# A change to a kernel

A Trainium2 kernel in raw Bass. Each change is traced through the code before it is run; then its result is given, and at the end why.

## The inputs

From the reference program:

~~~python
D_MODEL = 1024
BATCH = 1
SEQ = 1024
DEPTH = 1
D_MIX = D_MODEL
D_CONV = D_MIX // 2
N_CONV_HEADS = 8
CONV_WIDTH = 31
D_POOL = D_MIX - D_CONV
POOL_WINDOWS = (2, 4, 8, 16)
N_POOL_GROUPS = len(POOL_WINDOWS)
POOL_GROUP_DIM = D_POOL // N_POOL_GROUPS
D_IN = 2 * D_CONV + D_POOL
D_FF = 2816
FFN_CONV_WIDTH = 3
EPS = 1e-6
kernel_name = "hybrid_conformer_pool_convffn_block"
_drawn_inputs = setup_inputs
def setup_inputs(seed: int = 0) -> dict:
    key = jax.random.key(seed)
    ks = jax.random.split(key, 17)
    f32 = jnp.float32
    L = DEPTH
    def nrm(k, shape, scale):
        return jax.random.normal(k, shape, f32) * scale
    return {
        "x": jax.random.normal(ks[0], (BATCH, SEQ, D_MODEL), f32),
        "norm_mix_g": 1.0 + nrm(ks[1], (L, D_MODEL), 0.05),
        "w_in": nrm(ks[2], (L, D_MODEL, D_IN), D_MODEL ** -0.5),
        "conv_a_w": nrm(ks[3], (L, CONV_WIDTH, D_CONV), CONV_WIDTH ** -0.5),
        "conv_a_b": nrm(ks[4], (L, D_CONV), 0.02),
        "ln_a_g": 1.0 + nrm(ks[5], (L, D_CONV), 0.05),
        "ln_a_b": nrm(ks[6], (L, D_CONV), 0.02),
        "pool_w": nrm(ks[7], (L, N_POOL_GROUPS, POOL_GROUP_DIM, POOL_GROUP_DIM), POOL_GROUP_DIM ** -0.5),
        "pool_scale": 1.0 + nrm(ks[8], (L, D_POOL), 0.1),
        "w_out": nrm(ks[9], (L, D_MIX, D_MODEL), D_MIX ** -0.5),
        "norm_ffn_g": 1.0 + nrm(ks[10], (L, D_MODEL), 0.05),
        "w_up": nrm(ks[11], (L, D_MODEL, 2 * D_FF), D_MODEL ** -0.5),
        "conv_f_w": nrm(ks[12], (L, FFN_CONV_WIDTH, D_FF), FFN_CONV_WIDTH ** -0.5),
        "conv_f_b": nrm(ks[13], (L, D_FF), 0.02),
        "w_down": nrm(ks[14], (L, D_FF, D_MODEL), D_FF ** -0.5),
        "norm_final_g": 1.0 + nrm(ks[15], (D_MODEL,), 0.05),
    }
def setup_inputs(seed=0):
    import zlib
    import numpy as np
    out = dict(_drawn_inputs(seed))
    spreads = {}
    factors = {'conv_a_b': 3.925, 'ln_a_b': 7.258, 'conv_f_b': 6.64}
    for name, (base, spread) in spreads.items():
        noise = np.random.default_rng([zlib.crc32(name.encode()), seed]).standard_normal(out[name].shape)
        drawn = base * np.exp(spread * noise) if base else spread * noise
        out[name] = __import__('jax').numpy.asarray(drawn.astype(out[name].dtype))
    for name, factor in factors.items():
        out[name] = (out[name] * factor).astype(out[name].dtype)
    return out
~~~

## The kernel

This version passes the check below. Parts that the changes do not touch are left out, as marked.

~~~python
from contextlib import ExitStack
import concourse.bass as bass
from concourse import mybir
P = 128
BANK = 512
F32 = mybir.dt.float32
F32R = mybir.dt.float32r
ALU = mybir.AluOpType
ACT = mybir.ActivationFunctionType
def hybrid_block(nc, x, norm_mix_g, w_in, conv_a_w, conv_a_b, ln_a_g, ln_a_b, pool_w, pool_scale,
                 w_out, norm_ffn_g, w_up, conv_f_w, conv_f_b, w_down, norm_final_g, out):
    _, SEQ, D = x.shape
    DEPTH, TAPS, D_CONV = conv_a_w.shape
    GROUPS, GDIM = pool_w.shape[1:3]
# ... lines 15 to 19 left out
    TT = SEQ // P
    HALF = SEQ // 2
    HT = TT // 2
    CT = D_CONV // P
# ... lines 24 to 26 left out
    assert DEPTH == 1 and SEQ == D == 2 * BANK and GDIM == P and GROUPS == CT == 4
# ... lines 28 to 30 left out
    w_in_v = w_in[0].rearrange("(k p) n -> p k n", p=P)
    w_out_v = w_out[0].rearrange("(k p) n -> p k n", p=P)
    w_up_v = w_up[0].rearrange("(k p) n -> p k n", p=P)
    w_down_v = w_down[0].rearrange("(k p) n -> p k n", p=P)
    pool_w_v = pool_w[0].rearrange("g c d -> c g d")
    counter = [0]
# ... lines 37 to 52 stand in the diff
    J_CONST = J["const",]
    J_T1, J_OUT, J_T2 = ([J[kind, m] for m in range(TT)] for kind in ("t1", "out", "t2"))
    J_IN = [J["in", n] for n in range(2 * CT + GROUPS)]
    J_POOL = [J["pool", n] for n in range(GROUPS)]
    J_LN, J_BACK = ([[J[kind, h, b] for b in range(2)] for h in range(2)] for kind in ("ln", "back"))
    F_SLOT = 1
# ... lines 59 to 73 left out
    W_SLOT = (0, 1, 2, 0, 1, 2, 0, 1, 2, 3)
    def ffn_slot(kind, i):
        return 0 if isinstance(i, int) and i == CHUNKS - 1 and kind == "d" else "gvd".index(kind)
    POOL_UNITS = 3
    def half_count(q, t):
        return 2 * t + q + 1 if q < 2 else 2 * q + t + 1
    HI0, LO0 = 2 * U_FFN, 2 * (U_FFN - POOL_UNITS)
# ... lines 81 to 87 left out
    with ExitStack() as ctx:
        def sb(name, shape, dt=F32):
            return ctx.enter_context(nc.sbuf_tensor(name, shape, dt))
        def sem(name):
            return ctx.enter_context(nc.semaphore(name))
        ROWS = TAPS + 4
        BIAS, LN_G, LN_B, SCALE = range(TAPS, ROWS)
        x_sb = sb("x_sb", [P, TT, D])
        act_hi = sb("act_hi", [P, KT, SEQ], F32R)
# ... lines 97 to 101 left out
        z_sb = sb("z_sb", [P, 2, SEQ])
# ... lines 103 to 105 left out
        chan = sb("chan", [P, CT, ROWS])
# ... lines 107 to 118 left out
        with nc.sbuf_tensor("pw_hi", [P, GROUPS, P], F32R) as pw_hi:
            with nc.sbuf_tensor("pw_lo", [P, GROUPS, P], F32R) as pw_lo:
                pass
        gain = sb("gain", [P, D])
        with nc.sbuf_tensor("conv", [P, 2, CT, HALF], F32) as conv:
            with nc.sbuf_tensor("tokens", [P, GROUPS, SEQ], F32) as tokens:
                pass
            with nc.sbuf_tensor("w_hi3", [P, 2 * D], F32R) as w_hi3:
                with nc.sbuf_tensor("w_lo3", [P, 2 * D], F32R) as w_lo3:
# ... lines 128 to 134 left out
        pw_raw = conv[:, 1, 0, :].rearrange("p (g d) -> p g d", g=GROUPS)
        u = x_sb[:, HT:TT, :]
        slot = [ctx.enter_context(nc.psum_tensor(f"slot{s}", [P, 2 * BANK], F32)) for s in range(4)]
        def slot_of(n):
            return slot[SLOT[n]]
# ... lines 140 to 147 left out
        pe_done = sem("pe_done")
        chan_ready = sem("chan_ready")
        hi_done = sem("hi_done")
        lo_done = sem("lo_done")
# ... lines 152 to 157 left out
        act_hi_done = sem("act_hi_done")
# ... lines 159 to 161 left out
        u_half_done = sem("u_half_done")
        sig_done = sem("sig_done")
        u_done = sem("u_done")
        first_tap_done = sem("first_tap_done")
        product_done = sem("product_done")
        light_step = sem("light_step")
        conv_step = sem("conv_step")
        conv_done = [sem(f"conv_done{h}") for h in range(2)]
# ... lines 170 to 172 left out
        d_step = sem("d_step")
# ... lines 174 to 179 left out
        gate_one = sem("gate_one")
        gate_taps = sem("gate_taps")
        gate_silu = sem("gate_silu")
        gated = sem("gated")
        gv_hi_done = sem("gv_hi_done")
        gv_lo_done = sem("gv_lo_done")
# ... lines 186 to 202 stand in the diff
        read |= {J_T1[m]: (act_lo_done, DONE["t1", m]) for m in range(TT)}
        for j in range(CT):
            read[J_IN[2 * j]] = (u_done, j + 1)
            read[J_IN[2 * j + 1]] = (sig_done, j + 1)
            read[J_IN[2 * CT + j]] = (tokens_ready, j + 1)
            read[J_POOL[j]] = (act_lo_done, DONE["yb", j])
        for h in range(2):
            for b in range(2):
                read[J_LN[h][b]] = (z_done, HT * h + 2 * b + 2)
                read[J_BACK[h][b]] = (act_lo_done, DONE["ya", h, 2 * b + 1])
        for m in range(TT):
            read[J_OUT[m]] = (x1_done, m + 1)
            read[J_T2[m]] = (act_lo_done, DONE["t2", m])
# ... lines 216 to 223 left out
        def _(sp):
# ... lines 225 to 228 left out
            def load_unit(q):
                if q >= 2 + POOL_UNITS:
                    sp.wait_ge(lo_done, 2 * (q - 2 - POOL_UNITS) + 2)
                elif q >= 2:
# ... lines 233 to 252 left out
            sp.dma_start(raw_rows[0:TAPS, :], conv_a_w[0]).then_inc(consts_loaded, 16)
# ... lines 254 to 260 left out
            sp.wait_ge(pe_done, J_POOL[-1] + 1)
            load_gain(norm_ffn_g)
            sp.wait_ge(lo_done, LO0 - 2)
            load_ffn("g", 0, 0)
            sp.wait_ge(lo_done, LO0)
            load_ffn("v", 0, 1)
            for j in range(CT):
                for h in range(2):
                    sp.wait_ge(conv_done[h], j + 1)
                load_x(HT + j)
            sp.wait_ge(lo_done, LO0 + ffn_half("g", 0, 1))
            load_ffn("g", 1, 0)
            sp.wait_ge(lo_done, LO0 + ffn_half("v", 0, 1))
            load_ffn("v", 1, 1)
            def body(i, par, last=False):
                sp.wait_ge(lo_done, ffn_half("g", i, 1) + LO0)
                load_ffn("d", i - 1, par)
                if not last:
                    sp.wait_ge(lo_done, ffn_half("v", i, 1) + LO0)
                    load_ffn("g", i + 1, 1 - par)
                    sp.wait_ge(lo_done, ffn_half("d", i - 1, 1) + LO0)
# ... lines 282 to 287 left out
            sp.wait_ge(lo_done, LO0 + ffn_half("v", CHUNKS - 1, 1))
# ... lines 289 to 298 left out
        def _(pool):
# ... lines 300 to 306 left out
            def half_lo(q, t):
                s = W_SLOT[q]
# ... lines 309 to 312 left out
            def windows(g, before):
                pool.wait_ge(tokens_ready, GROUPS - g)
                if g == GROUPS - 1:
                    pool.wait_ge(u_done, CT)
                else:
                    pool.wait_ge(d_step, 3 * (GROUPS - 1 - g))
                src = tokens[:, g, :]
                for b in range(g + 1):
                    w, dst = 2 ** b, tmp[:, b % 2, :]
                    if b:
                        pool.wait_ge(window_step, before + 2 * b)
                    nc.gpsimd.tensor_tensor(dst[:, w:SEQ], src[:, w:SEQ], src[:, 0:SEQ - w],
                                            ALU.add).then_inc(window_step, 1)
                    nc.gpsimd.tensor_copy(dst[:, 0:w], src[:, 0:w]).then_inc(window_step, 1)
                    src = dst
            def light_taps(j, h, first=1, end=TAPS):
                pool.wait_ge(first_tap_done, light_first[j, h] + 1)
                for s in range(first, min(end, LIGHT[j, h])):
                    n = light_before[j, h] + s - 1
                    pool.wait_ge(product_done, n + 1)
                    if s > 1:
                        pool.wait_ge(light_step, n)
                    dst = conv[:, h, j, (s if h == 0 else 0):HALF]
                    nc.gpsimd.tensor_tensor(dst, dst, prod[:, n % RING, (s if h == 0 else 0):HALF],
                                            ALU.add).then_inc(light_step, 1)
            for t in range(2):
                for q in range(2):
                    half_lo(q, t)
            pool.wait_ge(pw_done, 1)
            nc.gpsimd.tensor_tensor(pw_lo[:, :, :], pw_raw, pw_hi[:, :, :].bitcast(F32),
                                    ALU.subtract).then_inc(pw_done, 1)
            half_lo(2, 0)
            half_lo(2, 1)
# ... lines 346 to 360 stand in the diff
            def norm_std(row, m):
                n = row * TT + m + 1
                act.wait_ge(squares_done, n - 1)
                squares = (z_sb if row == IN else tmp)[:, m % 2, :]
                nc.scalar.activation(squares, x_sb[:, m, :], ACT.Square,
                                     accum_out=sumsq[:, row, m:m + 1]).then_inc(squares_done, 1)
# ... lines 367 to 369 left out
            def transposed_hi(n, m):
                act.wait_ge(pe_done, n + 1)
                nc.scalar.activation(act_hi[:, :, m * P:(m + 1) * P],
                                     slot_of(n)[:, :].rearrange("p (k n) -> p k n", k=KT),
                                     ACT.Copy).then_inc(act_hi_done, 1)
            def half_hi(q, t):
                s, columns = W_SLOT[q], q < U_OUT
                nc.scalar.activation(half_of(w_hi[s][:, :], columns, t),
                                     half_of(raw[:, q % 2, :], columns, t), ACT.Copy).then_inc(hi_done, 1)
            def unit_hi(q, last_user=None):
                act.wait_ge(raw_loaded[q % 2], raw_loads(q, q % 2))
                if last_user is not None:
                    act.wait_ge(pe_done, last_user + 1)
                for t in range(2):
                    half_hi(q, t)
# ... lines 385 to 395 left out
            act.wait_ge(pe_done, J_CONST + 1)
            consts = slot_of(J_CONST)
            nc.scalar.activation(chan[:, :, :], consts[:, 0:CT * ROWS]
                                 .rearrange("p (c r) -> p c r", c=CT), ACT.Copy).then_inc(chan_ready, 1)
# ... lines 400 to 402 left out
            act.wait_ge(pe_done, J_T1[6] + 1)
            nc.scalar.activation(tmp[:, 0, 0:HALF], slot_of(J_IN[1])[:, 0:HALF], ACT.Sigmoid)\
# ... lines 405 to 408 left out
            def gate_sigmoid(j):
                n = J_IN[2 * j + 1]
                act.wait_ge(pe_done, n + 1)
                if j >= 2:
                    act.wait_ge(u_done, j - 1)
                a = HALF if j == 0 else 0
                nc.scalar.activation(tmp[:, j % 2, a:SEQ], slot_of(n)[:, a:SEQ], ACT.Sigmoid).then_inc(sig_done, 1)
            def pool_tokens(g):
                n = J_IN[2 * CT + GROUPS - 1 - g]
                act.wait_ge(pe_done, n + 1)
# ... lines 419 to 425 stand in the diff
                for s in range(max(first, 1), min(end, LIGHT[j, h])):
                    n = light_before[j, h] + s - 1
                    if n >= RING:
                        act.wait_ge(light_step, n - RING + 1)
                    a = max(h * HALF, s)
                    nc.scalar.activation(prod[:, n % RING, a - h * HALF:HALF], u[:, j, a - s:(h + 1) * HALF - s],
                                         ACT.Copy, scale=chan[:, j, TAPS - 1 - s:TAPS - s]).then_inc(product_done, 1)
            def ln_z(h):
# ... lines 434 to 438 left out
                for i in range(HT):
                    bank = slice((i % 2) * BANK, (i % 2 + 1) * BANK)
                    nc.scalar.activation(z_sb[:, i // 2, bank], slot_of(J_LN[h][i // 2])[:, bank], ACT.Identity,
                                         bias=shift[:, a + i:a + i + 1],
                                         scale=rstd[:, LN, a + i:a + i + 1]).then_inc(z_done, 1)
            def ln_silu(h):
                for j in range(CT):
                    n = J_BACK[h][j // 2]
                    y = slot_of(n)[:, (j % 2) * BANK:(j % 2 + 1) * BANK]
                    act.wait_ge(pe_done, n + 1)
                    nc.scalar.activation(y, y, ACT.Silu, scale=chan[:, j, LN_G:LN_G + 1],
                                         bias=chan[:, j, LN_B:LN_B + 1]).then_inc(silu_done, 1)
                    act.wait_ge(silu_done, h * CT + j + 1)
# ... lines 452 to 481 stand in the diff
                nc.scalar.activation(act_hi[:, CT + g, :], tokens[:, g, :], ACT.Copy).then_inc(act_hi_done, 1)
            def pool_output(n):
                g = GROUPS - 1 - n
                act.wait_ge(pe_done, J_POOL[n] + 1)
# ... lines 486 to 507 stand in the diff
                    act.wait_ge(pe_done, last_user + 1)
                nc.scalar.activation(half_of(w_hi[ffn_slot(kind, i)][:, :], kind != "d", t),
                                     half_of(raw[:, par, :], kind != "d", t), ACT.Copy).then_inc(hi_done, 1)
            def t2_std(m):
                act.wait_ge(x1_done, m + 1)
                if m >= 2:
# ... lines 514 to 524 stand in the diff
            t2_std(3)
            ln_silu(1)
            transposed_hi(J_T2[2], 2)
            for m in range(HT, TT):
                t2_std(m)
                transposed_hi(J_T2[m - 1], m - 1)
# ... lines 531 to 538 left out
            def body(i, par, first=False, last=False):
                q = i * 3 + (U_FFN + 1)
                gq, vq, gpar, vpar = (q + 1, q + 2, par, 1 - par) if not first else (U_FFN + 2, U_FFN + 3, 0, 1)
                if not first:
# ... lines 543 to 545 left out
                for t in range(2):
# ... lines 547 to 549 left out
                    act.wait_ge(pe_done, gate + 1)
                    if not first:
                        act.wait_ge(gv_lo_done, i * 2 + (t - 1))
                    nc.scalar.activation(tmp[:, t, :], slot[(F_SLOT + 2 * t) % 4][:, :], ACT.Identity,
# ... lines 554 to 563 left out
            body(0, 0, first=True)
# ... lines 565 to 576 left out
        def _(dve):
            def norm_apply(row, m, gains):
# ... lines 579 to 583 left out
                if row == FINAL:
                    if m >= 4:
                        dve.wait_ge(stored[m % 4], 16)
                    dst, done = raw[:, m % 4 // 2, (m % 2) * D:(m % 2 + 1) * D], out_ready
                else:
                    dst, done = tmp[:, m % 2, :], normed
                nc.vector.scalar_tensor_tensor(dst, x_sb[:, m, :], rstd[:, row, m:m + 1], gain[:, :],
                                               ALU.mult, ALU.mult).then_inc(done, 1)
            def transposed_lo(n, m, count):
                dve.wait_ge(act_hi_done, count)
                cols = slice(m * P, (m + 1) * P)
                nc.vector.tensor_tensor(act_lo[:, :, cols], slot_of(n)[:, :].rearrange("p (k n) -> p k n", k=KT),
                                        act_hi[:, :, cols].bitcast(F32), ALU.subtract).then_inc(act_lo_done, 1)
            def unit_lo(q):
                s, columns = W_SLOT[q], q < U_OUT
                for t in range(2):
                    dve.wait_ge(hi_done, 2 * q + t + 1)
                    nc.vector.tensor_tensor(half_of(w_lo[s][:, :], columns, t),
                                            half_of(raw[:, q % 2, :], columns, t),
                                            half_of(w_hi[s][:, :].bitcast(F32), columns, t),
                                            ALU.subtract).then_inc(lo_done, 1)
            for m in range(TT):
                norm_apply(IN, m, 1)
# ... lines 607 to 648 stand in the diff
                    for j, h, count in runs:
                        if n < count:
                            one_tap(j, h)
            def make_u(j, half=None):
                dve.wait_ge(sig_half_done if half == 0 else sig_done, j + 1)
                a, e = (0, SEQ) if half is None else (half * HALF, (half + 1) * HALF)
                nc.vector.tensor_tensor(u[:, j, a:e], slot_of(J_IN[2 * j])[:, a:e], tmp[:, j % 2, a:e],
                                        ALU.mult).then_inc(u_half_done if half == 0 else u_done, 1)
            def pool_difference(g):
                n = GROUPS - 1 - g
                w, sums = WINDOWS[g], tmp[:, g % 2, :]
                dve.wait_ge(window_step, WINDOW_STEPS[g])
                dve.wait_ge(small_ready, 1 + WINDOWS[-1])
                if n:
                    dve.wait_ge(d_step, 3 * n)
                nc.vector.tensor_tensor(edge[:, 0:w - 1], sums[:, 0:w - 1], inv_count[:, 0:w - 1],
                                        ALU.mult).then_inc(d_step, 1)
                nc.vector.scalar_tensor_tensor(tokens[:, g, w - 1:SEQ], sums[:, w - 1:SEQ], 1.0 / w,
                                               tokens[:, g, w - 1:SEQ], ALU.mult, ALU.subtract)\
                  .then_inc(d_step, 1)
                dve.wait_ge(d_step, 3 * n + 1)
                nc.vector.tensor_tensor(tokens[:, g, 0:w - 1], edge[:, 0:w - 1], tokens[:, g, 0:w - 1],
                                        ALU.subtract).then_inc(d_step, 1)
            def ln_stats(h):
                a, base = h * HT, LN_STEPS * h
                for i in range(HT):
                    n = J_LN[h][i // 2]
                    dve.wait_ge(pe_done, n + 1)
                    nc.vector.bn_stats(bn[:, a + i, :], slot_of(n)[:, (i % 2) * BANK:(i % 2 + 1) * BANK])\
                      .then_inc(ln_step, 1)
# ... lines 679 to 686 stand in the diff
                nc.vector.scalar_tensor_tensor(shift[:, a:a + HT], mean_var[:, a:a + HT, 0], -1.0,
                                               rstd[:, LN, a:a + HT], ALU.mult, ALU.mult).then_inc(ln_step, 1)
            def ya_lo(h, first=0, end=CT):
                for j in range(first, end):
                    cols = slice(h * HALF, (h + 1) * HALF)
                    dve.wait_ge(act_hi_done, DONE["ya", h, j])
                    nc.vector.tensor_tensor(act_lo[:, j, cols],
                                            slot_of(J_BACK[h][j // 2])[:, (j % 2) * BANK:(j % 2 + 1) * BANK],
                                            act_hi[:, j, cols].bitcast(F32), ALU.subtract)\
                      .then_inc(act_lo_done, 1)
            def x1(m):
                dve.wait_ge(pe_done, J_OUT[m] + 1)
                if m >= HT:
                    dve.wait_ge(x_loaded[m], 32)
                nc.vector.tensor_tensor(x_sb[:, m, :], x_sb[:, m, :], slot_of(J_OUT[m])[:, :],
                                        ALU.add).then_inc(x1_done, 1)
            def t2_lo(m):
                transposed_lo(J_T2[m], m, DONE["t2", m])
            def difference_lo(n):
                g = GROUPS - 1 - n
                dve.wait_ge(act_hi_done, DONE["diff", n])
                nc.vector.tensor_tensor(act_lo[:, CT + g, :], tokens[:, g, :], act_hi[:, CT + g, :].bitcast(F32),
                                        ALU.subtract).then_inc(act_lo_done, 1)
            def yb_lo(n):
                g = GROUPS - 1 - n
                dve.wait_ge(act_hi_done, DONE["yb", n])
                nc.vector.scalar_tensor_tensor(act_lo[:, CT + g, :], slot_of(J_POOL[n])[:, :],
                                               chan[:, g, SCALE:SCALE + 1], act_hi[:, CT + g, :].bitcast(F32),
                                               ALU.mult, ALU.subtract).then_inc(act_lo_done, 1)
            dve.wait_ge(normed, TT)
# ... lines 717 to 774 stand in the diff
            ln_stats(1)
            x1(3)
            norm_apply(FFN, 3, 2)
            ya_lo(1)
            x1(4)
            t2_lo(2)
            norm_apply(FFN, 4, 2)
            t2_lo(3)
            def ffn_lo(kind, i, t, par):
                s = ffn_slot(kind, i)
                dve.wait_ge(hi_done, ffn_half(kind, i, t) + HI0)
                nc.vector.tensor_tensor(half_of(w_lo[s][:, :], kind != "d", t),
                                        half_of(raw[:, par, :], kind != "d", t),
                                        half_of(w_hi[s][:, :].bitcast(F32), kind != "d", t),
                                        ALU.subtract).then_inc(lo_done, 1)
# ... lines 790 to 799 left out
            def gate(i, t):
                f = i * 2 + t
                c = fchan[:, f, :] if isinstance(i, int) else fchan[:, bass.ds(f, 1), :].squeeze(1)
                ps = slot[(F_SLOT + 2 * t) % 4]
                dve.wait_ge(last_tap_done, i * 2 + (t + 1))
                for s in (1, 2):
                    if s == 2:
                        dve.wait_ge(gate_one, i * 2 + (t + 1))
                    nc.vector.scalar_tensor_tensor(tmp[:, t, s:SEQ], ps[:, 0:SEQ - s],
                                                   c[:, FTAPS - 1 - s:FTAPS - s], tmp[:, t, s:SEQ],
                                                   ALU.mult, ALU.add).then_inc(gate_one if s == 1 else gate_taps, 1)
            def gate_times_value(i, t):
                dve.wait_ge(gate_silu, i * 2 + (t + 1))
                dve.wait_ge(pe_done, up_job(i, 2 * t + 1) + 1)
                nc.vector.tensor_tensor(tmp[:, t, :], tmp[:, t, :], slot[(F_SLOT + 2 * t + 1) % 4][:, :],
                                        ALU.mult).then_inc(gated, 1)
# ... lines 816 to 819 left out
            def add_down(i, m):
                dve.wait_ge(pe_done, down_job(i, m) + 1)
# ... lines 822 to 826 left out
                nc.vector.tensor_tensor(x_sb[:, m, :], x_sb[:, m, :], slot[(F_SLOT + m) % 4][:, :],
                                        ALU.add).then_inc(x2_done if last else x_added, 1)
# ... lines 829 to 863 left out
            dve.wait_ge(lo_done, LO0 + ffn_half("d", CHUNKS - 1, 1))
# ... lines 865 to 870 left out
        def _(pe):
            last_in = {}
            def slot_read(n):
                if SLOT[n] in last_in:
                    pe.wait_ge(*read[last_in[SLOT[n]]])
                last_in[SLOT[n]] = n
# ... lines 877 to 883 left out
            def constants():
# ... lines 885 to 894 left out
                mm.then_inc(pe_done, 1)
            def transpose_tile(n, m, count):
# ... lines 897 to 901 left out
                mm.then_inc(pe_done, 1)
# ... lines 903 to 905 left out
            def column_part(ps, s, t, h):
                w = [whole(b[s][:, :], True)[:, :, t * P:(t + 1) * P] for b in (w_hi, w_lo)]
                for k in range(KT):
                    mm = three_passes(ps[:, bank[h]], [b[:, k, :] for b in w],
                                      [a[:, k, bank[h]] for a in act], k == 0, k == KT - 1)
                return mm
            def column_tile(ps, s, t):
                column_part(ps, s, t, 0)
                column_part(ps, s, t, 1).then_inc(pe_done, 1)
            order = [(2 * (j // 2) + b, j % 2) for j in range(CT) for b in range(2)] + [(4, 1), (4, 0), (5, 1), (5, 0)]
            def in_projection(n):
                q, t = order[n]
                slot_read(J_IN[n])
                if q < POOL_UNITS:
                    pe.wait_ge(lo_pool_done, half_count(q, t))
                else:
                    pe.wait_ge(lo_done, 2 * (q - POOL_UNITS) + t + 1)
                column_tile(slot_of(J_IN[n]), W_SLOT[q], t)
            for n in range(2):
                slot_read(J_IN[n])
                pe.wait_ge(lo_pool_done, half_count(n, 0))
                pe.wait_ge(act_lo_done, DONE["t1", HT - 1])
# ... lines 928 to 933 left out
            pe.wait_ge(act_lo_done, DONE["t1", TT - 1])
            for n in range(2):
                column_part(slot_of(J_IN[n]), W_SLOT[n], 0, 1).then_inc(pe_done, 1)
            for n in range(2):
                pe.wait_ge(lo_pool_done, half_count(n, 1))
                slot_read(J_IN[2 + n])
                column_tile(slot_of(J_IN[2 + n]), W_SLOT[n], 1)
            def ln_to_tokens(h):
                pe.wait_ge(conv_done[h], CT)
                for b in range(2):
                    n = J_LN[h][b]
                    slot_read(n)
                    for i in range(2):
                        for j in range(CT):
                            cols = slice((2 * b + i) * P, (2 * b + i + 1) * P)
                            mm = nc.tensor.transpose(slot_of(n)[:, i * BANK + j * P:i * BANK + (j + 1) * P],
                                                     conv[:, h, j, cols], ident[:, :])
                    mm.then_inc(pe_done, 1)
            def ln_back(h):
                pe.wait_ge(z_done, HT * (h + 1))
                for b in range(2):
                    n = J_BACK[h][b]
                    slot_read(n)
                    for jj in range(2):
                        for i in range(HT):
                            at = (i % 2) * BANK + (2 * b + jj) * P
                            mm = nc.tensor.transpose(slot_of(n)[:, jj * BANK + i * P:jj * BANK + (i + 1) * P],
                                                     z_sb[:, i // 2, at:at + P], ident[:, :])
                    mm.then_inc(pe_done, 1)
            def out_units(m, rs, first=False, last=False):
                n = J_OUT[m]
                if first:
                    slot_read(n)
                cols = slice(m * P, (m + 1) * P)
                for r in rs:
                    q, k0 = U_OUT + r, OUT_ROWS[r]
                    made = ("ya", m // HT, CT - 1) if r < 2 else ("yb", 2 * r - 3)
                    pe.wait_ge(act_lo_done, DONE[made])
                    pe.wait_ge(lo_done, 2 * (q - POOL_UNITS) + 2)
                    for kk in range(2):
                        for h in range(2):
                            mm = three_passes(slot_of(n)[:, bank[h]], [a[:, k0 + kk, cols] for a in act],
                                              [whole(b[W_SLOT[q]][:, :], False)[:, kk, bank[h]] for b in (w_hi, w_lo)],
                                              first and r == rs[0] and kk == 0, last and r == rs[-1] and kk == 1)
                    if m == TT - 1 and r < 2:
                        mm.then_inc(out_used, 1)
                if last:
                    mm.then_inc(pe_done, 1)
            def out_projection(m):
# ... lines 983 to 997 stand in the diff
                pe.wait_ge(act_lo_done, DONE["diff", n])
                for h in range(2):
                    mm = three_passes(slot_of(J_POOL[n])[:, bank[h]], (pw_hi[:, g, :], pw_lo[:, g, :]),
                                      [a[:, CT + g, bank[h]] for a in act], True, True)
                mm.then_inc(pe_done, 1)
# ... lines 1003 to 1014 stand in the diff
            out_projection(2)
            t2(0)
            out_units(3, (0, 1), first=True)
            t2(1)
            out_units(3, (2,))
            ln_to_tokens(1)
            out_units(3, (3,), last=True)
            out_units(4, (2, 3), first=True)
            ln_back(1)
            out_units(5, (2, 3), first=True)
            out_units(4, (0, 1), last=True)
            t2(2)
            t2(3)
            out_units(5, (0, 1), last=True)
            t2(4)
            out_projection(6)
            t2(5)
            out_projection(7)
            def up(i, t, kind):
# ... lines 1034 to 1038 left out
                pe.wait_ge(lo_done, ffn_half(kind, i, t) + LO0)
                column_tile(slot[(F_SLOT + r) % 4], ffn_slot(kind, i), t)
            def down(i, par):
                last = isinstance(i, int) and i == CHUNKS - 1
                for m in range(TT):
# ... lines 1044 to 1050 left out
                    if m == 0:
                        pe.wait_ge(lo_done, ffn_half("d", i, 1) + LO0)
                        pe.wait_ge(gv_lo_done, i * 2 + 2)
                    cols = slice(m * P, (m + 1) * P)
                    for kk in range(2):
                        for h in range(2):
                            mm = three_passes(slot[(F_SLOT + m) % 4][:, bank[h]],
# ... lines 1058 to 1060 left out
                    mm.then_inc(pe_done, 1)
# ... lines 1062 to 1066 left out
            pe.wait_ge(act_lo_done, DONE["t2", HT - 1])
            for r, kind in enumerate("gv"):
                slot_read(J_FFN + r)
                pe.wait_ge(lo_done, LO0 + ffn_half(kind, 0, 0))
# ... lines 1071 to 1073 left out
            pe.wait_ge(lo_done, LO0 + ffn_half("g", 0, 1))
            column_part(slot_of(J_FFN + 2), ffn_slot("g", 0), 1, 0)
            pe.wait_ge(act_lo_done, DONE["t2", TT - 1])
            for r, kind in enumerate("gvg"):
                column_part(slot_of(J_FFN + r), ffn_slot(kind, 0), r // 2, 1).then_inc(pe_done, 1)
            slot_read(J_FFN + 3)
            pe.wait_ge(lo_done, LO0 + ffn_half("v", 0, 1))
# ... lines 1081 to 1106 left out
~~~

## The check

Each version is built for the chip and then run in the instruction-level simulator with its race detector on. The run must end, and the outputs must be finite and agree with the reference within bounds. A version can fail by a data race, a semaphore race, a deadlock, NaN or inf, wrong values, a read of memory that it has not written, or a refusal by the build. The simulator fills memory that was never written with NaN and refuses most reads of bytes that still belong to an earlier tile. The race detector takes semaphore waits and drains, with what follows from them, as order. Queue order serves between TensorE's matmuls and transposes, except in the row-tile case below; on another engine it does not order a compute instruction's write after an earlier compute instruction's read, whatever the distance. It also counts as data races, when nothing orders them, two engines on one PSUM bank and 32-partition quadrant, reads included; two matmuls from different row tiles of one tiling mode into one bank and quadrant; and two Pool instructions in which different Q7 cores both read or both write the same 16 partitions, the cores being counted from each operand's start partition. A wait on an engine's compute instruction covers its earlier compute instructions. Most reads of SBUF or PSUM bytes last written under another tensor's name are refused, padding included.

## Change 1, to the kernel above

~~~diff
--- before.py
+++ after.py
@@ -37,16 +37,18 @@
     def jobs(n):
         counter[0] += n
         return list(range(counter[0] - n, counter[0]))
+    CONV_SLOT = 3
     SLOT, J = {}, {}
     for key, s in (
-            [(("t1", 0), 3), (("t1", 1), 2), (("t1", 2), 1), (("t1", 3), 0), (("t1", 4), 2),
-             (("t1", 5), 3), (("t1", 6), 0), (("t1", 7), 3), (("const",), 0)] +
-            [(("in", n), (n + 1) % 4) for n in range(2 * CT + 3)] +
-            [(("ln", 0, 0), 0), (("ln", 0, 1), 1), (("back", 0, 0), 3), (("back", 0, 1), 0), (("in", 2 * CT + 3), 2)] +
-            [(("pool", 0), 3), (("pool", 1), 0), (("pool", 2), 3), (("pool", 3), 0)] +
-            [(("out", 0), 1), (("out", 1), 2), (("out", 2), 0), (("t2", 0), 3), (("t2", 1), 1),
-             (("ln", 1, 0), 3), (("ln", 1, 1), 0), (("out", 3), 2), (("back", 1, 0), 3), (("back", 1, 1), 0),
-             (("out", 4), 1), (("t2", 2), 3), (("t2", 3), 0), (("out", 5), 2), (("t2", 4), 1),
+            [(("t1", 0), 3), (("t1", 1), 2), (("t1", 2), 1), (("t1", 3), 0), (("t1", 4), 3),
+             (("t1", 5), 2), (("t1", 6), 3), (("t1", 7), 2), (("const",), 3)] +
+            [(("in", n), n % 3) for n in range(2 * CT + 2)] +
+            [(("ln", 0, 0), 1), (("ln", 0, 1), 2), (("in", 2 * CT + 2), 0),
+             (("back", 0, 0), 1), (("back", 0, 1), 2), (("in", 2 * CT + 3), 0)] +
+            [(("pool", n), 0) for n in range(GROUPS)] +
+            [(("out", 0), 1), (("out", 1), 2), (("out", 2), 0), (("t2", 0), 1), (("out", 3), 2), (("t2", 1), 1),
+             (("ln", 1, 0), 3), (("ln", 1, 1), 0), (("out", 4), 1), (("back", 1, 0), 3), (("back", 1, 1), 0),
+             (("out", 5), 2), (("t2", 2), 3), (("t2", 3), 0), (("t2", 4), 1),
              (("out", 6), 3), (("t2", 5), 2), (("out", 7), 0), (("t2", 6), 3), (("t2", 7), 0)]):
         J[key] = jobs(1)[0]
         SLOT[J[key]] = s
@@ -186,17 +188,17 @@
         x_added = sem("x_added")
         x2_done = sem("x2_done")
         out_ready = sem("out_ready")
-        PIECES = ([("t1", m) for m in range(TT)] + [("ya", 0, j) for j in range(CT)] +
-                  [("diff", 0), ("diff", 1), ("diff", 2), ("yb", 0), ("yb", 1), ("diff", 3), ("yb", 2), ("yb", 3)] +
+        PIECES = ([("t1", m) for m in range(TT)] + [("diff", 0)] + [("ya", 0, j) for j in range(CT)] +
+                  [("diff", 1), ("yb", 0), ("diff", 2), ("yb", 1), ("diff", 3), ("yb", 2), ("yb", 3)] +
                   [("t2", m) for m in range(HT - 2)] + [("ya", 1, j) for j in range(CT)] +
                   [("t2", m) for m in range(HT - 2, TT)])
         DONE = {piece: n + 1 for n, piece in enumerate(PIECES)}
-        LIGHT = {(0, 1): 17, (1, 0): 15, (2, 0): 16, (3, 0): 15, (2, 1): 17, (3, 1): 17}
-        APART = CT - 1
+        LIGHT = {(0, 0): 1, (0, 1): 20, (1, 0): 11, (2, 0): 11, (1, 1): 10, (3, 0): 11, (2, 1): 14, (3, 1): 12}
         light_before, light_first = {}, {}
         for jh in LIGHT:
             light_first[jh] = len(light_first)
             light_before[jh] = sum(LIGHT[b] - 1 for b in light_before)
+        conv_sum = [slot[CONV_SLOT][:, h * HALF:(h + 1) * HALF] for h in range(2)]
         WINDOW_STEPS = [sum(2 * (k + 1) for k in range(g, GROUPS)) for g in range(GROUPS)]
         LN_STEPS = 2 * HT + 2
         read = {J_CONST: (chan_ready, 2)}
@@ -346,15 +348,14 @@
             light_taps(0, 1)
             light_taps(1, 0)
             light_taps(2, 0)
+            light_taps(1, 1)
             light_taps(3, 0)
             windows(3, 0)
-            light_taps(2, 1, 1, 3)
             windows(2, WINDOW_STEPS[3])
-            light_taps(2, 1, 3, 4)
+            light_taps(2, 1, 1, 8)
             windows(1, WINDOW_STEPS[2])
-            light_taps(2, 1, 4, 5)
+            light_taps(2, 1, 8)
             windows(0, WINDOW_STEPS[1])
-            light_taps(2, 1, 5)
             light_taps(3, 1)
         @block.scalar
         def _(act):
@@ -419,7 +420,10 @@
                 nc.scalar.activation(tokens[:, g, :], slot_of(n)[:, :], ACT.Copy).then_inc(tokens_ready, 1)
             def light_products(j, h, first=0, end=TAPS):
                 if first == 0:
-                    act.wait_ge(u_done, j + 1)
+                    if (j, h) == (0, 0):
+                        act.wait_ge(u_half_done, 1)
+                    else:
+                        act.wait_ge(u_done, j + 1)
                     nc.scalar.activation(conv[:, h, j, :], u[:, j, h * HALF:(h + 1) * HALF], ACT.Identity,
                                          scale=chan[:, j, TAPS - 1:TAPS], bias=chan[:, j, BIAS:BIAS + 1])\
                       .then_inc(first_tap_done, 1)
@@ -452,30 +456,26 @@
                     nc.scalar.activation(act_hi[:, j, h * HALF:(h + 1) * HALF], y,
                                          ACT.Copy).then_inc(act_hi_done, 1)
             unit_hi(2)
+            light_products(0, 0)
             gate_sigmoid(0)
             act.wait_ge(pw_done, 2)
-            light_products(0, 1, 0, 9)
+            light_products(0, 1, 0, 8)
             unit_hi(3, J_IN[2])
-            light_products(0, 1, 9)
+            light_products(0, 1, 8)
             gate_sigmoid(1)
             unit_hi(4, J_IN[3])
             light_products(1, 0)
             gate_sigmoid(2)
-            light_products(2, 0, 0, 8)
             unit_hi(5, J_IN[6])
-            light_products(2, 0, 8)
+            light_products(2, 0)
+            light_products(1, 1)
             gate_sigmoid(3)
+            unit_hi(6, J_IN[7])
             light_products(3, 0)
-            unit_hi(6, J_IN[7])
             pool_tokens(3)
             pool_tokens(2)
             unit_hi(7, J_IN[9])
-            light_products(2, 1, 0, 5)
-            pool_tokens(1)
             ln_z(0)
-            light_products(2, 1, 5, 7)
-            ln_silu(0)
-            pool_tokens(0)
             def difference_hi(n):
                 g = GROUPS - 1 - n
                 act.wait_ge(d_step, 3 * (n + 1))
@@ -486,22 +486,23 @@
                 nc.scalar.activation(act_hi[:, CT + g, :], slot_of(J_POOL[n])[:, :], ACT.Copy,
                                      scale=chan[:, g, SCALE:SCALE + 1]).then_inc(act_hi_done, 1)
             difference_hi(0)
-            light_products(2, 1, 7, 8)
+            pool_tokens(1)
+            light_products(2, 1, 0, 8)
+            ln_silu(0)
             difference_hi(1)
+            pool_tokens(0)
+            pool_output(0)
+            light_products(2, 1, 8)
             difference_hi(2)
-            pool_output(0)
             pool_output(1)
-            light_products(2, 1, 8, 10)
+            light_products(3, 1, 0, 4)
             difference_hi(3)
             unit_hi(8, J_IN[2 * CT + 3])
-            light_products(2, 1, 10, 11)
             pool_output(2)
             act.wait_ge(act_lo_done, DONE["diff", GROUPS - 1])
             unit_hi(9)
-            light_products(2, 1, 11, 13)
             pool_output(3)
-            light_products(2, 1, 13)
-            light_products(3, 1, 0, 8)
+            light_products(3, 1, 4)
             def ffn_hi(kind, i, t, q, par, last_user=None):
                 act.wait_ge(raw_loaded[par], raw_loads(q, par))
                 if last_user is not None:
@@ -514,11 +515,8 @@
                     act.wait_ge(pe_done, J_T2[m - 2] + 1)
                 norm_std(FFN, m)
             t2_std(0)
-            light_products(3, 1, 8, 11)
             t2_std(1)
-            light_products(3, 1, 11, 15)
             transposed_hi(J_T2[0], 0)
-            light_products(3, 1, 15)
             t2_std(2)
             transposed_hi(J_T2[1], 1)
             ln_z(1)
@@ -607,42 +605,32 @@
                 if m >= 1:
                     transposed_lo(J_T1[m - 1], m - 1, DONE["t1", m - 1])
             transposed_lo(J_T1[TT - 1], TT - 1, DONE["t1", TT - 1])
-            apart_sum = [z_sb[:, h, 0:HALF] for h in range(2)]
             taps_made = {}
             conv_count = [0]
             last_step = {}
             def one_tap(j, h):
-                s = taps_made.get((j, h), LIGHT.get((j, h), 0))
+                s = taps_made.get((j, h), LIGHT[j, h])
                 taps_made[j, h] = s + 1
                 tap = chan[:, j, TAPS - 1 - s:TAPS - s]
                 a, e = max(h * HALF, s), (h + 1) * HALF
-                apart = j == APART
-                dst = (apart_sum[h] if apart else conv[:, h, j, :])[:, a - h * HALF:HALF]
-                if apart and s == LIGHT[j, h]:
-                    if h == 1:
-                        dve.wait_ge(pe_done, J_BACK[0][1] + 1)
+                dst = conv_sum[h][:, a - h * HALF:HALF]
+                if s == LIGHT[j, h]:
+                    if j:
+                        dve.wait_ge(conv_done[h], j)
                     op = nc.vector.tensor_scalar(dst, u[:, j, a - s:e - s], tap, None, ALU.mult)
-                elif s == 0:
-                    op = nc.vector.tensor_scalar(dst, u[:, j, a:e], tap, chan[:, j, BIAS:BIAS + 1],
-                                                 ALU.mult, ALU.add)
                 else:
-                    if s == LIGHT.get((j, h)):
-                        dve.wait_ge(light_step, light_before[j, h] + s - 1)
-                    else:
-                        dve.wait_ge(conv_step, last_step[j, h])
+                    dve.wait_ge(conv_step, last_step[j, h])
                     op = nc.vector.scalar_tensor_tensor(dst, u[:, j, a - s:e - s], tap, dst, ALU.mult, ALU.add)
-                if s == TAPS - 1 and not apart:
-                    op.then_inc(conv_done[h], 1)
-                else:
-                    op.then_inc(conv_step, 1)
-                    conv_count[0] += 1
-                    last_step[j, h] = conv_count[0]
-            def add_apart(h):
-                j, s = APART, LIGHT[APART, h]
-                a = s if h == 0 else 0
-                dve.wait_ge(light_step, light_before[j, h] + s - 1)
+                op.then_inc(conv_step, 1)
+                conv_count[0] += 1
+                last_step[j, h] = conv_count[0]
+            def conv_join(j, h):
+                a = LIGHT[j, h] if h == 0 else 0
+                dve.wait_ge(first_tap_done, light_first[j, h] + 1)
+                if LIGHT[j, h] > 1:
+                    dve.wait_ge(light_step, light_before[j, h] + LIGHT[j, h] - 1)
                 dve.wait_ge(conv_step, last_step[j, h])
-                nc.vector.tensor_tensor(conv[:, h, j, a:HALF], conv[:, h, j, a:HALF], apart_sum[h][:, a:HALF],
+                nc.vector.tensor_tensor(conv[:, h, j, a:HALF], conv_sum[h][:, a:HALF], conv[:, h, j, a:HALF],
                                         ALU.add).then_inc(conv_done[h], 1)
             def conv_taps(*runs):
                 for n in range(max(r[2] for r in runs)):
@@ -679,8 +667,6 @@
                 for i in range(HT):
                     dve.wait_ge(ln_step, base + i + 1)
                     nc.vector.bn_aggr(mean_var[:, a + i, :], bn[:, a + i, :]).then_inc(ln_step, 1)
-                if h == 0:
-                    pool_difference(3)
                 dve.wait_ge(ln_std_done, h + 1)
                 nc.vector.reciprocal(rstd[:, LN, a:a + HT], std[:, LN, a:a + HT]).then_inc(ln_step, 1)
                 dve.wait_ge(ln_step, base + 2 * HT + 1)
@@ -717,58 +703,60 @@
             dve.wait_ge(chan_ready, 2)
             make_u(0, 0)
             dve.wait_ge(u_half_done, 1)
-            conv_taps((0, 0, 11))
-            conv_taps((0, 0, 2))
+            conv_taps((0, 0, 14))
             make_u(0, 1)
-            conv_taps((0, 0, 16))
+            dve.wait_ge(u_done, 1)
+            conv_taps((0, 0, 16), (0, 1, 11))
+            conv_join(0, 0)
             unit_lo(3)
-            conv_taps((0, 0, 2))
             make_u(1)
+            dve.wait_ge(u_done, 2)
+            conv_taps((1, 0, 9))
+            conv_join(0, 1)
             unit_lo(4)
-            dve.wait_ge(u_done, 2)
-            conv_taps((1, 1, 10), (0, 1, 14))
+            conv_taps((1, 0, 11), (1, 1, 11))
+            conv_join(1, 0)
             make_u(2)
             dve.wait_ge(u_done, 3)
-            conv_taps((1, 1, 4), (1, 0, 16))
+            conv_taps((2, 0, 10), (1, 1, 10))
             unit_lo(5)
-            conv_taps((1, 1, 4))
+            conv_taps((2, 0, 10))
+            conv_join(1, 1)
+            conv_join(2, 0)
             make_u(3)
             dve.wait_ge(u_done, 4)
-            conv_taps((2, 0, 15))
-            conv_taps((3, 0, 16))
-            add_apart(0)
+            conv_taps((3, 0, 20), (2, 1, 6))
             unit_lo(6)
-            conv_taps((1, 1, 3))
+            conv_join(3, 0)
+            conv_taps((2, 1, 8))
+            pool_difference(3)
             ln_stats(0)
+            difference_lo(0)
             unit_lo(7)
-            conv_taps((1, 1, 5))
-            ya_lo(0, 0, 2)
             pool_difference(2)
-            ya_lo(0, 2)
-            difference_lo(0)
+            ya_lo(0)
             difference_lo(1)
             pool_difference(1)
+            conv_taps((2, 1, 3))
+            yb_lo(0)
+            conv_join(2, 1)
             difference_lo(2)
-            yb_lo(0)
             pool_difference(0)
             yb_lo(1)
             difference_lo(3)
             unit_lo(8)
             yb_lo(2)
             unit_lo(9)
-            conv_taps((1, 1, 1))
             yb_lo(3)
-            conv_taps((1, 1, 4), (3, 1, 4))
-            conv_taps((2, 1, 4))
+            conv_taps((3, 1, 10))
             x1(0)
-            conv_taps((2, 1, 2), (3, 1, 2))
             norm_apply(FFN, 0, 2)
+            conv_taps((3, 1, 4))
             x1(1)
-            conv_taps((2, 1, 2), (3, 1, 2))
             norm_apply(FFN, 1, 2)
-            conv_taps((2, 1, 6), (3, 1, 6))
+            conv_taps((3, 1, 5))
+            conv_join(3, 1)
             t2_lo(0)
-            add_apart(1)
             x1(2)
             norm_apply(FFN, 2, 2)
             t2_lo(1)
@@ -983,15 +971,12 @@
                 out_units(m, (0, 1, 2, 3), True, True)
             def t2(m):
                 transpose_tile(J_T2[m], m, TT + m + 1)
-            for n in range(4, 2 * CT + 3):
+            for n in range(4, 2 * CT + 2):
                 in_projection(n)
             ln_to_tokens(0)
-            q, t = order[-1]
-            slot_read(J_IN[-1])
-            pe.wait_ge(lo_done, 2 * (q - POOL_UNITS) + t + 1)
-            column_part(slot_of(J_IN[-1]), W_SLOT[q], t, 0)
+            in_projection(2 * CT + 2)
             ln_back(0)
-            column_part(slot_of(J_IN[-1]), W_SLOT[q], t, 1).then_inc(pe_done, 1)
+            in_projection(2 * CT + 3)
             def pool_product(n):
                 g = GROUPS - 1 - n
                 slot_read(J_POOL[n])
@@ -1003,12 +988,12 @@
             out_units(0, (0, 1), first=True)
             pe.wait_ge(pw_done, 2)
             pool_product(0)
+            out_units(1, (0,), first=True)
             pool_product(1)
-            out_units(1, (0,), first=True)
+            out_units(1, (1,))
             pool_product(2)
-            out_units(1, (1,))
+            out_units(0, (2,))
             pool_product(3)
-            out_units(0, (2,))
             out_units(1, (2,))
             out_units(0, (3,), last=True)
             out_units(1, (3,), last=True)
~~~

### Trace

1. Hunks in order.
- Slot table: new `CONV_SLOT = 3`. t1/const move to slots 3,2,1,0,3,2,3,2,3, in0 to in9 use `n % 3`, in10, in11 and all pool jobs use slot 0. The order of `ln`, `back`, `in`, `t2` and `out` keys changes, and each key takes its number from `jobs(1)`.
- `PIECES`: diff 0 moves ahead of ya 0, and diff/yb are reordered. `LIGHT` gets all eight (j,h), and `conv_sum` is the halves of slot 3 (two PSUM banks).
- Pool: new order of `light_taps`.
- ACT: `light_products(0, 0)` waits `u_half_done`; products, tokens and differences are reordered.
- DVE: `one_tap` sums into `conv_sum`, `conv_join` replaces `add_apart`, `pool_difference(3)` moves out of `ln_stats`, and the schedule is new.
- PE: `in_projection(10)` falls between `ln_to_tokens(0)` and `ln_back(0)`, 11 comes after, and the pool/out units are reordered down to `out_units(1, (3,), last=True)`.

2. Early slots. T1[4] goes to slot 3 after T1[0], T1[6] to slot 3 after T1[4], and const to slot 3 after T1[6]. Const's `slot_read` therefore waits on T1[6]'s `act_lo_done`. in0/in1 take slots 0/1, last used by T1[3]/T1[2], and no later t1 touches them. Does the conv sum overwrite const while ACT reads it? DVE has `dve.wait_ge(chan_ready, 2)` first, which is the same pair that `read[J_CONST]` uses. PE next uses slot 3 at `ln_to_tokens(1)`, behind `pe.wait_ge(conv_done[h], CT)` with h=1. conv_done[0] reached 4 earlier on the same DVE queue, so both banks are free.

3. PSUM operands. `one_tap` has u from SBUF and dst from PSUM; `conv_join` has conv_sum from PSUM and conv from SBUF. Each has one PSUM tensor input and fp32 writes, which the PSUM page of the Trainium skill allows. The first tap is a `tensor_scalar` write, so no stale data is read.

4. Tap counts. (0,0) gets 14+16=30=31-1; (0,1) 11=31-20; (1,0) 9+11=20; (1,1) 11+10=21; (2,0) 10+10=20; (2,1) 6+8+3=17; (3,0) 20; (3,1) 10+4+5=19. All reach 31. The first tap for j>0 waits `conv_done[h] >= j`: (2,1) follows join(1,1), the second increment, and (3,1) follows join(2,1), the third. For h=0 the join starts at `a = LIGHT`, exactly where the first sum write starts.

5. Light numbering. light_before is 0,0,19,29,39,48,58,71 for (0,0),(0,1),(1,0),(2,0),(1,1),(3,0),(2,1),(3,1). ACT issues first taps in that order, and Pool adds in that order without (0,0), which has no product. (0,0)'s join skips light_step and waits `first_tap_done >= 1`. `pw_raw` is conv[:,1,0], while `light_products(0, 0)` writes conv[:,0,0], so it may precede `pw_done`. The counts agree.

6. `PIECES`. ACT's order is diff0, ya0, diff1, yb0, diff2, yb1, diff3, yb2, yb3, and DVE's lo order is the same. The t2 and ya 1 order is t2 0, t2 1, ya 1, t2 2 onwards. Each `DONE` therefore names its own increment.

7. Middle dependencies. `pool_difference(3)` needs window_step 8, from windows(3), which needs token 1 and u_done 4; both come earlier. windows(1) needs d_step 6, from `pool_difference(2)`, which precedes `ya_lo(0)`. `conv_join(2, 1)` needs light_step 71. Its last products follow `pool_output(0)`, which needs pool job 0, then ya 0 and diff 0, all before it on DVE. No cycle is found there. RING's value is left out.

8. pe_done numbering, first part. PE completes in0..9, ln00, ln01, in10, back00, back01, in11, pool0..3, out0, out1. The table has the same order.

9. pe_done numbering, second part. Is the table's new order also PE's? Let B be pe_done after out1. The table after it reads out2, t2 0, **out3, t2 1, ln10, ln11, out4, back10, back11, out5**, t2 2, t2 3, t2 4. Values J+1 are: out2 B+1, t2 0 B+2, out3 B+3, t2 1 B+4, ln10 B+5, ln11 B+6, out4 B+7, back10 B+8, back11 B+9, out5 B+10, t2 2 B+11.
The PE lines after the last hunk are printed and unchanged: `out_projection(2)`, `t2(0)`, `out_units(3, (0, 1), first=True)`, `t2(1)`, `out_units(3, (2,))`, `ln_to_tokens(1)`, `out_units(3, (3,), last=True)`, `out_units(4, (2, 3), first=True)`, `ln_back(1)`, `out_units(5, (2, 3), first=True)`, `out_units(4, (0, 1), last=True)`, `t2(2)`. Real increments: out2 B+1, t2 0 B+2, t2 1 B+3, ln10 B+4, ln11 B+5, out3 B+6, back10 B+7, back11 B+8, out4 B+9. The two disagree.

10. Does the mismatch race first? `x1(3)` waits B+3, which t2 1 meets before out3 ends. But it stands after `ln_stats(1)` on DVE, whose second job waits B+6, and that is the real out3. So x1(3) is still ordered.
`transposed_hi(J_T2[1], 1)` waits B+4, the real ln10. That needs conv_done[1]=4, and `conv_join(3, 1)` precedes `t2_lo(0)` on DVE, so it arrives. ln11 in slot 0 waits `x1_done >= 3`; x1(2) comes before `t2_lo(1)`, so that passes. ln_stats' B+6 needs out3's r=3 unit, which only wants yb 3 and weights. These waits come late, but they come.

11. `ln_silu(1)`. For j=0,1 it waits J_BACK[1][0]+1 = B+8, the real back11, which needs only z_done and slot reads; this passes. For j=2,3 it waits J_BACK[1][1]+1 = B+9, the real completion of out4.
PE at `out_units(4, (0, 1), last=True)` has `made = ("ya", m // HT, CT - 1)` = ("ya", 1, 3) and runs `pe.wait_ge(act_lo_done, DONE[made])`. That count comes from DVE's `ya_lo(1)` at j=3, after `act_hi_done` for ("ya", 1, 3), which ACT issues inside `ln_silu(1)` at j=3. ACT is stopped at j=2 waiting for B+9, while pe_done stands at B+8. PE waits DVE, DVE waits ACT, ACT waits PE. Does another instruction raise pe_done? out5's earlier units have no `last`, and t2(2) sits behind the stopped instruction in PE's queue. Nothing does.

12. Weighing. The PSUM conv sum, the riskiest new access, is closed by `chan_ready` and `conv_done`. The cycle in step 11 holds on every schedule, and no earlier race was found. The forecast is a deadlock around `ln_silu(1)` and out4, because the job table was reordered while PE's later order stayed.

Verdict before the run: it deadlocks (chance of passing: 3 in 100).

### Result

The version failed with a data race.

~~~text
RaceCondition: Single-core race (core 0)
WRITE(act_hi) without proper synchronization with prior op READ(act_hi) which is PE instruction #610, but this WRITE is only synchronized with PE instructions through #586.
Prior Instruction I-3183 :  PE Matmult out=[dt.float32@slot0_set:[[1024, 128], [1, 512]]] in=[dt.float32r@act_hi_set+7168:[[8192, 128], [1, 512]], dt.float32r@w_lo2_set+1920:[[2048, 128], [1, 128]]] start_tensor_calc=False stop_tensor_calc=True tile_size=(128, 128) tile_position=(0, 0) 
Current Instruction I-778 : ACT Activation wait:S[d_step]>=3 out=[dt.float32r@act_hi_set+7168:[[8192, 128], [1, 1024]]] in=[dt.float32@tokens_set+3072:[[4096, 128], [1, 1024]], 0, 1, 0] func=ActivationFunctionType.Copy  update:S[act_hi_done]++1
~~~

## Trying a fix

ACT's `difference_hi(0)` writes `act_hi` at offset 7168, row k = 7, after `d_step` 3. PE #610 reads it with `w_lo2` offset 1920 = 7*256+128, so unit 5, t = 1: `J_IN[10]`. ACT is ordered only through #586. Formerly `pool_tokens(0)`, which waits for `J_IN[11]`, came first; the change moved the write ahead of `pool_tokens(1)`. Job 11 also now follows `ln_back(0)` whole, so `ln_silu(0)` would overwrite its first-half rows. One wait for `J_IN[-1]` before `difference_hi(0)` covers both. It must follow `pool_tokens(1)`, because job 11 reuses slot 0 and waits for `tokens_ready` 3. Separately, step 9's job numbers differ from PE's completions, giving step 11's cycle; the table must regain PE's order with its new slots.

~~~diff
--- before.py
+++ after.py
@@ -47,7 +47,7 @@
              (("back", 0, 0), 1), (("back", 0, 1), 2), (("in", 2 * CT + 3), 0)] +
             [(("pool", n), 0) for n in range(GROUPS)] +
-            [(("out", 0), 1), (("out", 1), 2), (("out", 2), 0), (("t2", 0), 1), (("out", 3), 2), (("t2", 1), 1),
-             (("ln", 1, 0), 3), (("ln", 1, 1), 0), (("out", 4), 1), (("back", 1, 0), 3), (("back", 1, 1), 0),
-             (("out", 5), 2), (("t2", 2), 3), (("t2", 3), 0), (("t2", 4), 1),
+            [(("out", 0), 1), (("out", 1), 2), (("out", 2), 0), (("t2", 0), 1), (("t2", 1), 1),
+             (("ln", 1, 0), 3), (("ln", 1, 1), 0), (("out", 3), 2), (("back", 1, 0), 3), (("back", 1, 1), 0),
+             (("out", 4), 1), (("t2", 2), 3), (("t2", 3), 0), (("out", 5), 2), (("t2", 4), 1),
              (("out", 6), 3), (("t2", 5), 2), (("out", 7), 0), (("t2", 6), 3), (("t2", 7), 0)]):
         J[key] = jobs(1)[0]
@@ -486,6 +486,7 @@
                 nc.scalar.activation(act_hi[:, CT + g, :], slot_of(J_POOL[n])[:, :], ACT.Copy,
                                      scale=chan[:, g, SCALE:SCALE + 1]).then_inc(act_hi_done, 1)
+            pool_tokens(1)
+            act.wait_ge(pe_done, J_IN[-1] + 1)
             difference_hi(0)
-            pool_tokens(1)
             light_products(2, 1, 0, 8)
             ln_silu(0)
~~~

Every in-projection read of `act_hi` now precedes the first difference and `ln_silu(0)`, and DVE's `act_lo` writes inherit that order. Job 11 needs `pool_tokens(1)` and `ln_z(0)`, both ahead of the wait, so no cycle forms. The table follows PE's completions again: slot 1 takes t2 0, then t2 1 behind `t2_lo(0)`, which ACT and DVE reach. Left-out waits and a further hidden race remain the risk. Chance of passing: 77 in 100.

The patched version passed the check.

The pass confirms that the new wait and the restored job table together satisfy the check; neither hunk ran alone, so step 11's deadlock and the `ln_silu(0)` hazard stay proven by reading only, and the patched version was not run on a chip. The wait is a cure: it orders the overwrites behind their readers. It gives up overlapping `difference_hi(0)` with in10, and `light_products(2, 1, 0, 8)` and the ACT work from there to `pool_tokens(0)` with in11. The products touch neither `act_hi` nor `act_lo`, so their overlap was harmless; `ln_silu(0)` had to be kept behind in11's first half, and `difference_hi(1)` behind all of in11.

## Why change 1 failed

The rule is that a write must be ordered, by one wait or by a chain of waits, after all earlier readers of its bytes on other engines; it comes from the message and from the Trainium skill's architecture page, where engines are ordered only by semaphores. Before the change, the four `pool_tokens` waits guarded chunk 7, and in11's first half standing before `ln_back(0)` guarded `ln_silu(0)`'s writes to columns 0:HALF.

A chip would be harmed. in11 reuses slot 0, so its `slot_read` waits `tokens_ready` >= 3, which `pool_tokens(1)` supplies. ACT is strict FIFO by the Trainium skill's PSUM page and that wait covers its earlier instructions, so in the failing version in11 always reads the overwritten chunk 7. For in10, the engines run unsynchronized.

The trace in hindsight. Step 7 left the gap. What it says of `d_step`, windows and cycles holds, but it never asked who still reads `act_hi` chunk 7 at `difference_hi(0)`, now that `pool_tokens(1)` and `pool_tokens(0)` stand after it. Step 8 even listed in10, back00, back01 and in11 after the `ln` jobs, and step 6 checked only that counts match. Listing the waits that used to precede the write would have shown the gap. `ln_silu(0)` against in11 was missed in the same way. Step 12 rested its forecast of a deadlock on "no earlier race was found", but the trace had not looked for overwrites of `act_hi` under its readers, and one does come earlier.

The deadlock of steps 9 to 11 recounts correctly: back11 is B+9 in the table and B+8 on PE, where B+9 is out4. It lies later, and no run shown reports it. The patched version does not have it: its table reads t2 1, ln10, ln11, out3, back10, back11, out4, which is PE's order.

To carry over. When a change delays reads of a buffer or moves an overwrite of it earlier, list every remaining reader of the overwritten bytes and find the wait on the writing engine that covers each, besides checking that counters match.
